# A change to a kernel

A Trainium2 kernel in raw Bass. Each change is traced through the code before it is run; then its result is given, and at the end why.

## The inputs

From the reference program:

~~~python
D_MODEL = 1024
BATCH = 1
SEQ = 1024
DEPTH = 1
DEC_BATCH = 1
DEC_SEQ = 32
PAST_LEN = 1024
CHUNK = 64
D_MIX = D_MODEL
GDN_WIDTH = D_MIX // 2
GDN_HEAD_DIM = 128
GDN_HEADS = GDN_WIDTH // GDN_HEAD_DIM
CONV_W = 4
QKV_A = 3 * GDN_WIDTH
DIFF_WIDTH = D_MIX - GDN_WIDTH
DIFF_HEAD_DIM = 64
DIFF_HEADS = DIFF_WIDTH // (2 * DIFF_HEAD_DIM)
DIFF_V_DIM = 2 * DIFF_HEAD_DIM
Q_BLOCK = 128
N_BUCKETS = 32
REL_MAX_DIST = 128
PEER_HEADS = 8
N_KEYS = 128
N_EXPERTS = N_KEYS * N_KEYS
PEER_D_KEY = 256
PEER_HALF = PEER_D_KEY // 2
PEER_TOPK = 16
PEER_BLOCK = 256
EPS = 1e-6
F32 = jnp.float32
OFF_Z = QKV_A
OFF_A = OFF_Z + GDN_WIDTH
OFF_B = OFF_A + GDN_HEADS
OFF_QB = OFF_B + GDN_HEADS
OFF_KB = OFF_QB + DIFF_WIDTH
OFF_VB = OFF_KB + DIFF_WIDTH
IN_COLS = OFF_VB + DIFF_WIDTH
kernel_name = 'hybrid_gdn_diffattn_peer_stream'
~~~

The reference program's inputs, by name, type and shape:

~~~text
x_prompt: float32 [1, 1024, 1024]
x_sample: float32 [1, 32, 1024]
c_prompt: float32 [1, 1024]
c_sample: float32 [1, 1024]
cache_k: float32 [1, 1, 1024, 4, 128]
cache_v: float32 [1, 1, 1024, 4, 128]
state_gdn: float32 [1, 1, 4, 128, 128]
state_conv: float32 [1, 1, 3, 1536]
w_ada: float32 [1, 1024, 6144]
b_ada: float32 [1, 6144]
norm1: float32 [1, 1024]
norm2: float32 [1, 1024]
w_in: float32 [1, 1024, 3592]
conv_w: float32 [1, 4, 1536]
a_log: float32 [1, 4]
dt_bias: float32 [1, 4]
gdn_onorm: float32 [1, 128]
lam_q1: float32 [1, 64]
lam_k1: float32 [1, 64]
lam_q2: float32 [1, 64]
lam_k2: float32 [1, 64]
diff_subln: float32 [1, 128]
w_out: float32 [1, 1024, 1024]
peer_wq: float32 [1, 1024, 2048]
peer_keys: float32 [1, 8, 2, 128, 128]
peer_u: float32 [1, 16384, 1024]
peer_v: float32 [1, 16384, 1024]
rel_table: float32 [32, 4]
final_norm: float32 [1024]
~~~

## The kernel

This version passes the check below. Parts that the changes do not touch are left out, as marked.

~~~python
import math
from collections import Counter
from contextlib import ExitStack
import numpy as np
import concourse.bass as bass
from concourse import mybir
FP32 = mybir.dt.float32
U32 = mybir.dt.uint32
ACT = mybir.ActivationFunctionType
ALU = mybir.AluOpType
AX = mybir.AxisListType
P = 128
D = 1024
DC = D // P
SEQ = 1024
NT = SEQ // P
NTILES = NT + 1
LS = 32
PAST = 1024
H = 4
# ... lines 21 to 23 left out
IN_COLS = QKV + REST
RZ, RA, RB, RQ, RK, RV = 0, 512, 516, 520, 1032, 1544
CONV_W = 4
EPS = 1e-6
NEG = -1e30
LAM_INIT = 0.8 - 0.6 * math.exp(-0.3 * 0)
NB = 32
WREL = 384
# ... lines 32 to 38 stand in the diff
def before(t, unit=1):
    return (t + 1) * unit
def wait_apart(eng, sem, value):
    eng.wait_ge(sem, value)
    eng.sem_inc(PASSED[eng.engine], 1)
PASSED = {}
NAMED = Counter()
def bc(ap, shape):
    return ap.to_broadcast(shape)
class Memory:
    def __init__(self, nc, ctx):
        self.nc, self.ctx, self.sems, self.open_block = nc, ctx, [], None
    def sb(self, name, shape, dt=FP32):
        return self.ctx.enter_context(self.nc.sbuf_tensor(self.named(name), shape, dt))
# ... lines 53 to 73 left out
class Apart:
    def __init__(self, nc, ctx, keeper):
        self.nc, self.ctx, self.keeper, self.sems = nc, ctx, keeper, []
    def sb(self, name, shape, dt=FP32):
        return self.ctx.enter_context(self.nc.sbuf_tensor(self.keeper.named(name), shape, dt))
# ... lines 79 to 81 left out
def condition(nc, g, d):
    with ExitStack() as ctx, Memory(nc, ctx) as m:
        GC = 512
# ... lines 85 to 89 left out
        sq = m.sb("sq", [P, D])
        VECS = 2 * DC + 48 + DC
        vecs = m.sb("vecs", [VECS, P])
        cT = m.sb("cT", [P, VECS])
        cS = m.sb("cS", [P, 2, DC])
# ... lines 95 to 102 left out
        zeroed, sumsq, mean_done, root_done = m.sem("zeroed"), m.sem("sumsq"), m.sem("mean_done"), m.sem("root_done")
        rstd_done, setup = m.sem("rstd_done"), m.sem("setup")
        PS = g["PS"]
# ... lines 106 to 119 left out
        def _(act):
# ... lines 121 to 125 left out
            def squares(n):
# ... lines 127 to 133 left out
                act.activation(sq[:, :], xall[:, b, :], ACT.Square,
                               accum_out=ms[:, (n - 1) % NTILES:(n - 1) % NTILES + 1]).then_inc(sumsq, 1)
# ... lines 136 to 141 left out
            def columns_of_w_in(n):
                cols = slice(n * GC, min((n + 1) * GC, IN_COLS))
# ... lines 144 to 158 left out
        def _(pool):
# ... lines 160 to 162 left out
            pool.affine_select(out=g["ident"][:, :], in_=g["ident"][:, :], compare_op=ALU.not_equal, fill=1.0,
                               base=0, pattern=[[-1, P]], channel_multiplier=1).then_inc(setup, 1)
# ... lines 165 to 208 left out
def project(nc, g, d):
    with ExitStack() as ctx, Memory(nc, ctx) as m:
        xt = m.sb("xt", [P, D])
        xn = m.sb("xn", [P, D])
        hT = m.sb("hT", [P, 2, DC, P])
        stage = m.sb("stage", [P, IN_COLS])
# ... lines 215 to 217 left out
        ss = m.sb("ss", [P, 8])
        rs = m.sb("rs", [P, 8])
# ... lines 220 to 226 left out
        PS = g["PS"]
        GROUPS = [(c * 512, min(512, IN_COLS - c * 512)) for c in range(8)]
# ... lines 229 to 267 left out
        def _(act):
# ... lines 269 to 285 left out
            def finish_conv(t):
# ... lines 287 to 290 left out
                for b in range(8):
                    last = act.activation(sh[:, 1, b * P:(b + 1) * P], sh[:, 0, b * P:(b + 1) * P], ACT.Square,
                                          accum_out=ss[:, b:b + 1])
# ... lines 294 to 315 left out
        def _(pe):
# ... lines 317 to 324 left out
            def products(t, p, more=True):
                pe.wait_ge(s["hT_ready"], now(t))
                for n, (c, w) in enumerate(GROUPS):
# ... lines 328 to 334 left out
                    for k in range(DC):
                        last = pe.matmul(PS[:, n % 6, 0:w], hT[:, p, k, :], g["w_in"][:, k, c:c + w], start=(k == 0), stop=(k == DC - 1))
                    last.then_inc(s["group_psum"], 1)
            transposes(0)
# ... lines 339 to 345 stand in the diff
                dve.sem_inc(s[n], 1)
            def modulate(t, p, peeled=False):
                dve.wait_ge(s["hT_psum"], now(t))
                if not peeled:
                    dve.wait_ge(s["group_psum"], NGRP * (t - 1) + 1)
                for k in range(DC):
                    last = dve.tensor_scalar(hT[:, p, k, :], PS[:, 6 + k // 4, (k % 4) * P:(k % 4 + 1) * P],
                                             g["scT"][:, t, k:k + 1], g["shT"][:, t, k:k + 1], ALU.mult, ALU.add)
                last.then_inc(s["hT_ready"], 1)
            def conv(t):
                dve.wait_ge(dma["shifted"], (3 * t + 4) * 16)
                dve.wait_ge(dma["qkv_stored"], now(t, 16))
                for j in range(3):
                    dve.tensor_tensor(sh[:, j, :], sh[:, j, :], wconv[:, j, :], ALU.mult)
                dve.tensor_tensor(stage[:, 0:QKV], stage[:, 0:QKV], wconv[:, 3, :], ALU.mult).then_inc(s["conv_start"], 1)
                dve.wait_ge(s["conv_start"], now(t))
                dve.tensor_tensor(sh[:, 0, :], sh[:, 0, :], sh[:, 1, :], ALU.add)
                dve.tensor_tensor(sh[:, 2, :], sh[:, 2, :], stage[:, 0:QKV], ALU.add).then_inc(s["conv_taps"], 1)
                dve.wait_ge(s["conv_taps"], now(t))
                dve.tensor_tensor(sh[:, 0, :], sh[:, 0, :], sh[:, 2, :], ALU.add).then_inc(s["conv_sum"], 1)
            def l2norm(t):
                dve.wait_ge(s["squares"], now(t))
                dve.tensor_scalar(ss[:, :], ss[:, :], EPS, None, ALU.add).then_inc(s["mean"], 1)
                dve.wait_ge(s["root"], now(t))
                dve.reciprocal(rs[:, :], rs[:, :]).then_inc(s["rstd"], 1)
                dve.wait_ge(s["rstd"], now(t))
                for b in range(8):
                    last = dve.tensor_scalar(sh[:, 0, b * P:(b + 1) * P], sh[:, 0, b * P:(b + 1) * P], rs[:, b:b + 1],
                                             P ** -0.5 if b < H else 1.0, ALU.mult, ALU.mult)
                last.then_inc(s["normed"], 1)
            modulate(0, 0, peeled=True)
            dve.wait_ge(once, 16 * CONV_W)
            with dve.Fori(0, LAST // 2) as j:
                for t, p in ((2 * j, 1), (2 * j + 1, 0)):
# ... lines 380 to 385 stand in the diff
    with ExitStack() as ctx, Memory(nc, ctx) as m:
        LEVELS = 7
# ... lines 388 to 420 left out
        S = m.sb("S", [P, H, P])
# ... lines 422 to 431 left out
        masks, small, gates_in, gates, gates_ps = m.sem("g_masks"), m.sem("g_small"), m.sem("g_in"), m.sem("g_gates"), m.sem("g_gps")
        act_gates, out_done = m.sem("g_actg"), m.sem("g_out")
        PS = g["PS"]
        ident, ones = g["ident"], g["ones"]
        TMAT, UMAT = 0, 1
        MASKS = 6
        def bank(b, w=H * P):
            return PS[:, b, 0:w].rearrange("p (h c) -> p h c", h=H)
        def col(x, t):
            return bc(x[:, t, :].unsqueeze(2), [P, H, P])
        def row(x, n=H):
            return bc(x.unsqueeze(1), [P, n, P])
# ... lines 444 to 446 left out
            return (LEVELS - 1) * t + l + 1
# ... lines 448 to 459 stand in the diff
            for n in dma:
                sp.sem_inc(dma[n], 16)
            rest = g["rest"]
            sp.dma_start(ab[:, :, :], rest[0:FRONT, :, RA:RQ].rearrange("t p c -> p t c")).then_inc(small, 16)
            sp.dma_start(alog[:, :], d["a_log"][0].partition_broadcast(P)).then_inc(small, 16)
            sp.dma_start(dtb[:, :], d["dt_bias"][0].partition_broadcast(P)).then_inc(small, 16)
            sp.dma_start(onorm[:, :], d["gdn_onorm"][0].partition_broadcast(P)).then_inc(small, 16)
# ... lines 467 to 494 left out
        def _(pool):
# ... lines 496 to 516 left out
            def levels(t, p):
                wait_apart(pool, s["b_ready"], now(t))
                for l in range(LEVELS):
                    for a in range(PAIRS):
                        wait_apart(pool, z_psum[a], max(1, at_level(t - 1, l)) if isinstance(t, int) else at_level(t - 1, l))
                        if l == 0:
                            wait_apart(pool, tu_ready[a], max(1, at_level(t - 1, l)) if isinstance(t, int) else at_level(t - 1, l))
                    pool.tensor_tensor(lb[:, l, :, :], bm[:, p, :, :], row(lvl[:, l, :]), ALU.mult).then_inc(s["lb_ready"], 1)
            levels(0, 0)
# ... lines 526 to 531 stand in the diff
                act.sem_inc(s[n], 1)
            for a in range(PAIRS):
                act.sem_inc(z_sb[a], 1)
            act.wait_ge(gates_in, 2)
            act.activation(sp1[:, :, :], sp1[:, :, :], ACT.Exp, scale=-1.0).then_inc(act_gates, 1)
# ... lines 537 to 543 left out
            def body(i, p, levels, state, rows):
# ... lines 545 to 589 left out
        def _(pe):
# ... lines 591 to 600 left out
            def body(i, p, levels, state, rows):
# ... lines 602 to 613 left out
                def products(l):
                    if not levels:
                        return
                    for a in range(PAIRS):
                        pe.wait_ge(z_sb[a], at_product(i, l))
                        for j in range(2):
                            u = tu[:, p, a, UMAT, j, :]
                            if l < LEVELS - 1:
                                pe.matmul(PS[:, 6 + a, j * P:(j + 1) * P], u, zz[:, a, j, :], start=True, stop=True)
                            last = pe.matmul(PS[:, 6 + a, (2 + j) * P:(3 + j) * P], zz[:, a, j, :], u, start=True, stop=True)
                        last.then_inc(w_psum[a], 1)
# ... lines 625 to 686 left out
        def _(dve):
# ... lines 688 to 712 left out
            def body(i, p, levels, state, rows):
# ... lines 714 to 797 left out
            iterations(dve, body)
# ... lines 799 to 801 left out
DIAGS = 4
GRP = 2
# ... lines 804 to 810 stand in the diff
        self.emit, self.count, self.lag, self.at = emit, count, lag, 0
    def upto(self, n):
# ... lines 813 to 825 left out
def some(eng, sem, value):
    if value > 0:
        eng.wait_ge(sem, value)
def group(t):
    return int(t == NT)
def number(t, n):
    return t * NSLOT + n
def on_dve(c):
    return c % NSLOT > 2 * LAG and any(a <= c < b and c % every == 0 for a, b, every in EVERY)
# ... lines 835 to 842 stand in the diff
        self.base, self.step = base, step
        self.KT = m.sb("KT", [P, H, min(t1, NT) * P + (LS if t1 > NT else 0)])
# ... lines 845 to 875 left out
        self.v_in = self.s["v_in"]
        self.of_head, self.of_extra = {}, {}
# ... lines 878 to 886 stand in the diff
        t = self.tile(n)
        return [range(r, min(r + 4, t + 1, NT)) for r in range(0, min(t + 1, NT), 4)] + ([range(NT, NTILES)] if t == NT else [])
# ... lines 889 to 896 left out
        d, s, t0 = self.d, self.s, self.t0
# ... lines 898 to 902 left out
    def past_loads(self, sp):
        g, d, s, t0 = self.g, self.d, self.s, self.t0
# ... lines 905 to 908 left out
        sp.dma_start(self.V[:, :, :], rest[:, :, RV:REST].rearrange("t p c -> p t c")).then_inc(s["v_in"], 16)
# ... lines 910 to 912 left out
        sp.dma_start(self.wout[:, :, :], d["w_out"][0].rearrange("(k p) c -> p k c", p=P)).then_inc(s["wout_in"], 16)
    def sync(self, sp, more=()):
        g, d, s, t0 = self.g, self.d, self.s, self.t0
        rest = g["rest"]
        tiles = range(self.t1 - t0)
        if t0:
            self.small_loads(sp)
# ... lines 920 to 926 stand in the diff
            for tl in tiles:
                yield self.at(H * tl, 24) if tl else self.at(0)
                some(sp, s["y_psum"], 2 * tl - 1)
                sp.dma_start(self.oat[:, :], g["oa_scratch"][t0 + tl]).then_inc(self.oa_in, 16)
        def residual():
            for tl in tiles:
# ... lines 933 to 935 left out
                else:
                    sp.dma_start(self.x1[0:LS, :], d["x_sample"][0]).then_inc(s["x_in"], 16)
# ... lines 938 to 964 left out
    def scalar(self, act):
        s, n_heads = self.s, self.n
        PS, KT, qz, sc, aT, mT = self.g["PS"], self.KT, self.qz, self.sc, self.aT, self.mT
# ... lines 968 to 971 left out
        def start():
            yield 10
            act.wait_ge(s["lam_dve"], 2)
            act.activation(self.lam2[:, :], self.lam2[:, :], ACT.Exp).then_inc(s["lam_act"], 1)
# ... lines 976 to 1018 left out
        def norms():
            for tl in range(self.t1 - self.t0):
# ... lines 1021 to 1024 left out
                for h in range(H):
                    last = act.activation(self.y[:, h * P:(h + 1) * P], self.ob[:, tl % 2, h, :], ACT.Square,
                                          accum_out=self.obs[:, h:h + 1])
# ... lines 1028 to 1050 left out
        PS, ident, KT, qz, sc, aT, mT = g["PS"], g["ident"], self.KT, self.qz, self.sc, self.aT, self.mT
# ... lines 1052 to 1161 left out
    def vector(self, dve):
        g, s, n_heads = self.g, self.s, self.n
        PS, sc, ls, inv = g["PS"], self.sc, self.ls, self.inv
        SK = PS[:, :, :].rearrange("p b c -> p (b c)")
        SCALE = 64 ** -0.5
        def start():
            yield 8
            dve.wait_ge(s["small"], 16 * 6)
            for j in range(2):
                last = dve.scalar_tensor_tensor(self.lamw[:, j, :], self.lamv[:, 2 * j, :], 1.0, self.lamv[:, 2 * j + 1, :], ALU.mult, ALU.mult,
                                                accum_out=self.lam2[:, j:j + 1])
                last.then_inc(s["lam_dve"], 1)
            yield 12
            dve.wait_ge(s["lam_act"], 1)
            dve.scalar_tensor_tensor(self.nlam[:, :], self.lam2[:, 1:2], -LAM_INIT, self.lam2[:, 0:1], ALU.add, ALU.subtract).then_inc(s["lam_dve"], 1)
            dve.tensor_scalar(self.subln[:, :], self.subln[:, :], 1.0 - LAM_INIT, None, ALU.mult).then_inc(s["lam_dve"], 1)
# ... lines 1178 to 1234 left out
                dve.tensor_scalar(self.obs[:, :], self.obs[:, :], 1.0 / P, EPS, ALU.mult, ALU.add).then_inc(s["mean"], 1)
# ... lines 1236 to 1239 left out
                dve.tensor_tensor(o, o, bc(self.obs[:, :].unsqueeze(2), [P, H, P]), ALU.mult).then_inc(s["normed"], 1)
# ... lines 1241 to 1265 left out
class Router:
# ... lines 1267 to 1273 left out
    def __init__(self, nc, g, d, m, stage, routes, banks=((2, 3), (4, 5), (2, 3)), streamed=False):
        self.g, self.d, self.r, self.stage, self.routes = g, d, g["route"], stage, routes
# ... lines 1276 to 1295 left out
        self.rows = m.sb("rows", [P, 2, D])
# ... lines 1297 to 1300 left out
    def first_loads(self, sp, blocks=4):
# ... lines 1302 to 1308 left out
        at = self.wq[:, b % 2, :, :] if self.streamed else self.wq[:, :, b * 512:(b + 1) * 512]
# ... lines 1310 to 1312 left out
        def at(p):
            return w0 + p * (w1 - w0) / NSLOT
# ... lines 1315 to 1357 left out
        r, q, PS = self.r, rt, self.g["PS"]
        SK = PS[:, :, :].rearrange("p b c -> p (b c)")
        def at(p):
            return w0 + p * (w1 - w0) / NSLOT
# ... lines 1362 to 1395 left out
        r, q, PS, ident = self.r, rt, self.g["PS"], self.g["ident"]
        SK = PS[:, :, :].rearrange("p b c -> p (b c)")
        def at(p):
            return w0 + p * (w1 - w0) / NSLOT
# ... lines 1400 to 1444 left out
    def route_vector(self, dve, rt, w0, w1):
        r, q, g = self.r, rt, self.g
        PS, sc, v, ix, ixf, tv, ti = g["PS"], self.sc, self.v, self.ix, self.ixf, self.tv, self.ti
# ... lines 1448 to 1452 left out
        def at(p):
            return w0 + p * (w1 - w0) / NSLOT
        yield at(4)
        dve.wait_ge(r["square"], q + 1)
        dve.tensor_scalar(self.ssr[:, :], self.ssr[:, :], 1.0 / D, EPS, ALU.mult, ALU.add).then_inc(r["mean"], 1)
# ... lines 1458 to 1563 left out
        dve.scalar_tensor_tensor(g["idx"][:, rt % HELD, :], self.ef[:, 0, :], float(P), self.ef[:, 1, :], ALU.mult, ALU.add).then_inc(r["idx_ready"], 1)
# ... lines 1565 to 1567 left out
        dve.wait_ge(r["gsum"], q + 1)
        dve.reciprocal(self.gs[:, :], self.gs[:, :]).then_inc(r["ginv"], 1)
        dve.wait_ge(r["ginv"], q + 1)
        dve.tensor_tensor(gt, gt, bc(self.gs[:, :].unsqueeze(2), [P, PH, TOPK]), ALU.mult).then_inc(r["gate_ready"], 1)
def in_psum(t):
    return t == 0 or t >= FRONT
def from_router(t):
    return FRONT <= t < NT
def kept_rows(t):
    return sum(not from_router(u) for u in range(t + 1))
class Experts:
    HBANK = 6
    def __init__(self, nc, g, d, m):
        self.g, self.d = g, d
        self.steps = [(t, 0, SLOTS[t]) for t in range(NTILES)] + [(None, 0, 0)]
        self.r = g["route"]
        names = "h2_psum taken scaled x2 square mean root rstd yn yw fold1 folded dotted gelu coef diag v_used summed x1e_in fin_in g2_in packed"
        self.f = {n: m.sem("e_" + n) for n in names.split()}
        self.h2_in = [m.sem("e_h2_in0"), m.sem("e_h2_in1")]
        self.y_out = m.sem("e_y_out")
        self.u_in = [m.sem(f"e_u_in{j}") for j in range(RU)]
        self.v_in = [m.sem(f"e_v_in{j}") for j in range(RV_)]
# ... lines 1590 to 1603 left out
    def pool(self, pool):
# ... lines 1605 to 1639 left out
        def tiles():
            yield -1
            g2_row(0)
            start_tile(0)
            for t in range(1, NTILES):
                yield number(t, 0 if group(t) else -16)
                start_tile(t)
# ... lines 1647 to 1670 left out
    def row(self, turn, parts=(), lag=0):
        emits, woven, at = [], list(parts), 0
# ... lines 1673 to 1675 left out
        for k, (t, lo, hi) in enumerate(self.steps):
            slot, flush, more = turn(k)
# ... lines 1678 to 1729 left out
        f, g, PS = self.f, self.g, self.g["PS"]
# ... lines 1731 to 1745 left out
    def vector(self, dve, k):
        t, lo, hi = self.steps[k]
        f, g, fi = self.f, self.g, k - 1
        PS = g["PS"]
# ... lines 1750 to 1770 left out
        def slot(n):
# ... lines 1772 to 1783 left out
            dve.scalar_tensor_tensor(g["ubuf"][:, c % RU, :], g["ubuf"][:, c % RU, :], 1.0, h2, ALU.mult, ALU.mult,
                                     accum_out=g["dots"][:, lo + n:lo + n + 1]).then_inc(f["dotted"], 1)
# ... lines 1786 to 1823 left out
    def folding(self, dve):
# ... lines 1825 to 1827 left out
        dve.tensor_copy(g["fold"][:, :].rearrange("p (r c) -> p r c", r=4), bc(g["fold_s"][:, :].unsqueeze(1), [P, 4, LS])).then_inc(f["fold1"], 1)
    def folded(self, pe):
        f, g, PS = self.f, self.g, self.g["PS"]
        pe.wait_ge(f["fold1"], 3)
        for c in range(2):
# ... lines 1833 to 1850 stand in the diff
        self.w = m.sb("wst", [P, 2, DC, 512])
        self.wab = m.sb("wab", [P, DC, 8])
        self.st = m.sb("st", [P, 3, 512])
        self.small = m.sb("taps_rows", [self.TAPS + CONV_W * 12, P])
        self.taps = m.sb("taps", [P, self.TAPS + CONV_W * 12])
# ... lines 1856 to 1869 stand in the diff
        self.kept = [m.sem(f"q_kept{j}") for j in range(3)]
    def at(self, k, off=0):
        return self.base + k * self.step + off
    def columns(self, c):
# ... lines 1874 to 1879 stand in the diff
        wv = d["w_in"][0].rearrange("(k p) c -> p k c", p=P)
        half = self.TAPS // 2
# ... lines 1882 to 1884 left out
        def streams():
            yield -1
            sp.dma_start(self.small[0:half, :], g["pre"][t0 * P:t0 * P + 3, :].rearrange("j (b c) -> (j b) c", c=P)).then_inc(s["small_in"], 16)
            sp.dma_start(self.small[half:2 * half, :], d["state_conv"][0, 0].rearrange("j (b c) -> (j b) c", c=P)).then_inc(s["small_in"], 16)
            sp.dma_start(self.small[2 * half:, :], d["conv_w"][0].rearrange("j (b c) -> (j b) c", c=P)).then_inc(s["small_in"], 16)
# ... lines 1890 to 1896 stand in the diff
            weights(1)
            sp.dma_start(self.wab[:, :, :], wv[:, :, QKV + RA:QKV + RQ]).then_inc(s["wab_in"], 16)
            for j in range(2, len(groups)):
                k = max(x for x, (c, _) in enumerate(self.units) if c == groups[j - 2])
                yield self.at(k, self.step / 2 + 0.3)
                sp.wait_ge(s["y_psum"], k + 1)
# ... lines 1903 to 1909 stand in the diff
                    sp.dma_start(g["rest"][t0 + i, :, a:a + 512], self.st[:, j % 3, :]).then_inc(self.kept[j % 3], 16)
        def ends():
            yield self.at(self.BLOCKS, 14)
            sp.wait_ge(s["ends_sb"], 1)
            for j, name in enumerate(("new_conv_p", "new_conv_s")):
                sp.dma_start(d[name][0, 0].rearrange("j (b c) -> (j b) c", c=P), self.ends[j * half:(j + 1) * half, :]).then_inc(s["out_stored"], 16)
        weave(Between(None, 0), streams(), kept(), ends())
        total = self.stored(len(self.units) - 1)
        for j in range(3):
            sp.wait_ge(self.kept[j], 16 * len(range(j, total, 3)))
        sp.wait_ge(s["y_sb"], len(self.units))
        sp.wait_ge(s["normed"], 8)
        sp.wait_ge(s["v_rows"], 4)
# ... lines 1923 to 1929 stand in the diff
                yield 3 + 2 * i
                t = self.t0 + i
                act.wait_ge(self.x_in[i], 16)
# ... lines 1933 to 1950 stand in the diff
                    act.activation(self.z[:, i, :, :], y.rearrange("p (h c) -> p h c", h=H), ACT.Silu).then_inc(s["y_sb"], 1)
                elif c == self.TAIL:
                    act.activation(self.ab[:, :, :], y[:, 0:8 * n].rearrange("p (t c) -> p t c", t=n), ACT.Copy).then_inc(s["y_sb"], 1)
                else:
# ... lines 1955 to 1983 stand in the diff
            act.activation(self.ends[:, :], PS[0:self.TAPS, self.TB[0], 0:P], ACT.Copy).then_inc(s["ends_sb"], 1)
# ... lines 1985 to 1991 stand in the diff
            pe.wait_ge(s["small_in"], 48)
            rows = self.TAPS + CONV_W * 12
            pe.transpose(PS[:, self.TB[0], 0:rows], self.small[:, :], ident[0:rows, 0:rows]).then_inc(s["taps_psum"], 1)
        def tiles():
            for i in range(n):
                yield 5 + 2 * i
                pe.wait_ge(s["normal"], i + 1)
                some(pe, s["hT_sb"], i)
                for k in range(DC):
                    a = self.XB[0] * 512 + k * P
                    last = pe.transpose(SK[:, a:a + P], self.xt[:, i, k * P:(k + 1) * P], ident[:, :])
                last.then_inc(s["hT_psum"], 1)
# ... lines 2004 to 2011 stand in the diff
                    pe.wait_ge(s["wab_in"], 16)
                    for x in range(n):
                        for j in range(DC):
                            last = pe.matmul(bank[:, 8 * x:8 * x + 8], self.hT[:, j, x * P:(x + 1) * P], self.wab[:, j, :], start=(j == 0), stop=(j == DC - 1))
                        if x == 1:
# ... lines 2017 to 2022 stand in the diff
                for j in range(DC):
# ... lines 2024 to 2031 stand in the diff
        def back():
            for k in range(self.BLOCKS):
                yield self.at(k, self.step / 2 + 7.2)
                pe.wait_ge(s["silu"], k + 1)
                some(pe, s["normed"], min(k - 1, 8))
                some(pe, s["v_rows"], k - 9)
# ... lines 2038 to 2046 stand in the diff
            pe.wait_ge(s["y_sb"], self.BLOCKS)
            pe.wait_ge(s["v_rows"], 4)
            pe.transpose(PS[0:self.TAPS, self.TB[0], 0:P], self.tails[:, :, :, :].rearrange("p s j b -> p (s j b)"), ident[:, :]).then_inc(s["ends_psum"], 1)
        return [taps(), tiles(), products(), back(), ends()]
    def vector(self, dve):
        g, s, n = self.g, self.s, self.n
        PS, wide = g["PS"], self.wide
# ... lines 2054 to 2061 stand in the diff
        def tiles():
            for i in range(n):
                t = self.t0 + i
                yield 7 + 2 * i
                dve.wait_ge(s["hT_psum"], i + 1)
                for k in range(DC):
                    a = self.XB[0] * 512 + k * P
                    last = dve.tensor_scalar(self.hT[:, k, i * P:(i + 1) * P], SK[:, a:a + P], g["scT"][:, t, k:k + 1], g["shT"][:, t, k:k + 1], ALU.mult, ALU.add)
                last.then_inc(s["hT_sb"], 1)
        def convolved():
            for k in range(self.BLOCKS):
                yT, acc, p = self.yT[:, k % 3, :], self.acc[:, k % 2, :], self.step / 2
# ... lines 2074 to 2079 left out
                for j in range(3):
# ... lines 2081 to 2083 left out
                    dve.scalar_tensor_tensor(acc, yT[:, j:j + wide - 3], tap(j), acc, ALU.mult, ALU.add).then_inc(s["tapped"] if j < 2 else s["sum"], 1)
                if k < 8:
                    yield self.at(k, p + 10.2)
                    dve.wait_ge(s["squares"], k + 1)
                    dve.tensor_scalar(self.ss[:, k % 2, :], self.ss[:, k % 2, :], EPS, None, ALU.add).then_inc(s["mean"], 1)
                    yield self.at(k, p + 12)
# ... lines 2090 to 2102 stand in the diff
        self.qkv, self.z, self.ab = kept
        n = self.n
        self.base, self.apart = base, apart
# ... lines 2106 to 2119 left out
        self.S = m.sb("S", [P, 2, H, P])
# ... lines 2121 to 2126 left out
        levels = sorted((self.level(i, l), i, l) for i in range(n) for l in range(self.LEVELS))
# ... lines 2128 to 2137 left out
    def bank(self, b):
        return self.g["PS"][:, b, :].rearrange("p (h c) -> p h c", h=H)
# ... lines 2140 to 2146 left out
        g, d, s, t0, n = self.g, self.d, self.s, self.t0, self.n
        rest = g["rest"]
        def start():
            yield -1
            sp.dma_start(self.alog[:, :], d["a_log"][0].partition_broadcast(P)).then_inc(s["small"], 16)
            sp.dma_start(self.dtb[:, :], d["dt_bias"][0].partition_broadcast(P)).then_inc(s["small"], 16)
            sp.dma_start(self.onorm[:, :], d["gdn_onorm"][0].partition_broadcast(P)).then_inc(s["small"], 16)
            sp.dma_start(self.tri[:, :], g["masks"][:, 0:P]).then_inc(s["masks"], 16)
            sp.dma_start(self.neg[:, :], g["masks"][:, P:2 * P]).then_inc(s["masks"], 16)
            sp.dma_start(self.lvl[:, :, :], g["masks"][:, 2 * P:(2 + self.LEVELS) * P].rearrange("p (l c) -> p l c", l=self.LEVELS)).then_inc(s["masks"], 16)
            sp.dma_start(self.S[:, 0, :, :], g["state"].rearrange("p (h c) -> p h c", h=H)).then_inc(s["state_in"], 16)
            sp.dma_start(self.S[:, 1, :, :], d["state_gdn"][0, 0].rearrange("h k v -> k h v")).then_inc(s["state_in"], 16)
# ... lines 2159 to 2242 left out
        PS, ident, ones = g["PS"], g["ident"], g["ones"]
        def start():
            yield 11
            pe.wait_ge(s["masks"], 48)
            pe.wait_ge(s["gates"], 1)
            gv = self.gw[:, :, :].rearrange("p t h -> p (t h)")
            pe.matmul(PS[:, self.A, 0:n * H], self.tri[:, :], gv, start=True, stop=True)
            pe.matmul(PS[:, self.B, 0:n * H], ones[:, :], gv, start=True, stop=True).then_inc(s["gates_ps"], 1)
# ... lines 2251 to 2315 left out
        PS, ident = g["PS"], g["ident"]
# ... lines 2317 to 2343 left out
        g, s, n, t0 = self.g, self.s, self.n, self.t0
        PS, ident = g["PS"], g["ident"]
# ... lines 2346 to 2439 left out
                dve.tensor_scalar(self.oss[:, :], self.oss[:, :], 1.0 / P, EPS, ALU.mult, ALU.add).then_inc(s["mean"], 1)
# ... lines 2441 to 2457 left out
        PS, ident = g["PS"], g["ident"]
# ... lines 2459 to 2489 left out
class Stream:
    def __init__(self, e, stages, entered):
        self.e, self.stages, self.entered = e, stages, entered
    def sync(self, sp):
        for n, (_, stage, sems) in enumerate(self.stages):
# ... lines 2495 to 2500 left out
        for n, (place, stage, _) in enumerate(self.stages):
# ... lines 2502 to 2515 left out
def stream(nc, g, d):
    with ExitStack() as ctx, Memory(nc, ctx) as m:
        e, entered = Experts(nc, g, d, m), m.sem("entered")
        stages = []
        def stage(place, make):
            with ExitStack() as own:
                apart = Apart(nc, own, m)
                stages.append((place, make(apart), apart.sems))
        stage(0, lambda m: Router(nc, g, d, m, 1, [(t, ROUTE_FROM + ROUTE_STEP * (t - 1), ROUTE_FROM + ROUTE_STEP * (t - 1) + ROUTE_LONG) for t in range(1, FRONT)]))
# ... lines 2525 to 2533 stand in the diff
        for _, s, _ in stages:
            s.experts = e
# ... lines 2536 to 2563 left out
        rows = router.wq[:, :, :, :].rearrange("p s (v k) c -> p s v (k c)", v=4)
        PS, ident = g["PS"], g["ident"]
# ... lines 2566 to 2629 left out
def build(nc, d):
    with ExitStack() as ctx:
# ... lines 2632 to 2634 left out
        g["PS"] = ctx.enter_context(nc.psum_tensor("PS", [P, 8, 512], FP32))
        g["ident"] = m.sb("ident", [P, P])
# ... lines 2637 to 2650 left out
        g["masks"] = nc.dram_tensor("masks_scratch", [P, 9 * P], FP32, kind="Internal").ap()
        g["state"] = nc.dram_tensor("state_scratch", [P, 512], FP32, kind="Internal").ap()
        g["modrows"] = nc.dram_tensor("modrows_scratch", [2, 4, D], FP32, kind="Internal").ap()
        for eng in (nc.sync, nc.vector, nc.gpsimd):
# ... lines 2655 to 2664 left out
            g["wout"] = mm.sb("wout", [P, DC, D])
            g["V"] = mm.sb("V", [P, FRONT, 512])
# ... lines 2667 to 2695 left out
~~~

## The check

Each version is built for the chip and then run in the instruction-level simulator with its race detector on. The run must end, and the outputs must be finite and agree with the reference within bounds. A version can fail by a data race, a semaphore race, a deadlock, NaN or inf, wrong values, a read of memory that it has not written, or a refusal by the build. The simulator fills memory that was never written with NaN and refuses most reads of bytes that still belong to an earlier tile. The race detector takes semaphore waits and drains, with what follows from them, as order. Queue order serves between TensorE's matmuls and transposes, except in the row-tile case below; on another engine it does not order a compute instruction's write after an earlier compute instruction's read, whatever the distance. It also counts as data races, when nothing orders them, two engines on one PSUM bank and 32-partition quadrant, reads included; two matmuls from different row tiles of one tiling mode into one bank and quadrant; and two Pool instructions in which different Q7 cores both read or both write the same 16 partitions, the cores being counted from each operand's start partition. A wait on an engine's compute instruction covers its earlier compute instructions. Most reads of SBUF or PSUM bytes last written under another tensor's name are refused, padding included.

## Change 1, to the kernel above

~~~diff
--- before.py
+++ after.py
@@ -32,7 +32,7 @@
 PH = 8
 TOPK = 16
 NSLOT = PH * TOPK
-FRONT = 5
+FRONT = 4
 LAST = FRONT - 1
 def now(t, unit=1):
     return (t + 2) * unit
@@ -339,7 +339,9 @@
             with pe.Fori(0, LAST // 2) as j:
                 products(2 * j, 0)
                 products(2 * j + 1, 1)
-            products(LAST, 0, more=False)
+            for t in range(LAST // 2 * 2, LAST):
+                products(t, t % 2)
+            products(LAST, LAST % 2, more=False)
         @block.vector
         def _(dve):
             for n in ("hT_ready", "conv_start", "conv_taps", "conv_sum", "mean", "rstd", "normed"):
@@ -380,6 +382,10 @@
                     modulate(t + 1, p)
                     conv(t)
                     l2norm(t)
+            for t in range(LAST // 2 * 2, LAST):
+                modulate(t + 1, (t + 1) % 2)
+                conv(t)
+                l2norm(t)
             conv(LAST)
             l2norm(LAST)
 def deltanet(nc, g, d):
@@ -448,12 +454,8 @@
         def iterations(eng, body):
             body(-1, 1, False, False, True)
             body(0, 0, True, False, True)
-            with eng.Fori(0, (LAST - 2) // 2) as j:
-                body(2 * j + 1, 1, True, True, True)
-                body(2 * j + 2, 0, True, True, True)
-            body(LAST - 1, 1, True, True, True)
-            body(LAST, 0, True, True, False)
-            body(LAST + 1, 1, False, True, False)
+            for t in range(1, LAST + 2):
+                body(t, t % 2, t <= LAST, True, t < LAST)
         block = m.block()
         @block.sync
         def _(sp):
@@ -526,6 +528,8 @@
             with pool.Fori(0, LAST // 2) as j:
                 levels(2 * j + 1, 1)
                 levels(2 * j + 2, 0)
+            for t in range(LAST // 2 * 2 + 1, LAST + 1):
+                levels(t, t % 2)
         @block.scalar
         def _(act):
             for n in ("exp_rows", "decay", "kT_sb", "qT_sb", "vn_sb", "o_copied", "o_squares", "o_root"):
@@ -804,7 +808,7 @@
 HELD = FRONT
 LAG = 4
 ROUTE_FROM, ROUTE_STEP, ROUTE_LONG = 4, 30.5, 52.5
-PROJECT_AT, DELTA_AT, ATTEND_AT, ROUTE_AT = 145, 292, 427, 604
+PROJECT_AT, DELTA_AT, ATTEND_AT, ROUTE_AT = 115, 223, 332, 476
 EVERY = ((PROJECT_AT, DELTA_AT, 2), (DELTA_AT, ATTEND_AT, 8), (ATTEND_AT, NSLOT * FRONT, 4))
 class Between:
     def __init__(self, emit, count, lag=0):
@@ -835,8 +839,8 @@
 class Attention:
     QKB, YB, TB, KB = 7, 6, (4, 5), (2, 3)
     KW = [P * (t + 1) for t in range(NT)] + [PAST + LS]
-    def __init__(self, nc, g, d, m, t0, t1, wout, V, base, step):
-        self.g, self.d = g, d
+    def __init__(self, nc, g, d, m, t0, t1, wout, V, base, step, pace=1.0):
+        self.g, self.d, self.pace = g, d, pace
         self.t0, self.t1, self.n = t0, t1, (t1 - t0) * H
         self.wout = m.sb("wout", [P, DC, D]) if wout is None else wout
         self.V = m.sb("V", [P, NTILES, 512]) if V is None else V
@@ -878,9 +882,9 @@
         self.blocks = t0 + (NT if t1 > NT else 0)
     def at(self, n, off=0):
         late = 2 * self.step if self.t1 > NT and n >= H * (NT - self.t0) else 0
-        return self.base + late + n * self.step + off
+        return self.base + late + n * self.step + off * self.pace
     def at_values(self, n, off):
-        return self.at(n, 3 * self.step - 5.8 + off)
+        return self.at(n, off - 5.8) + 3 * self.step
     def tile(self, n):
         return self.t0 + n // H
     def rounds(self, n):
@@ -920,7 +924,7 @@
             self.past_loads(sp)
         def queries():
             for tl in tiles[:-1]:
-                yield self.at(H * (tl + 1), -8.8 - self.step)
+                yield self.at(H * (tl + 1) - 1, -8.8)
                 sp.wait_ge(s["qk_psum"], H * (tl + 1))
                 sp.dma_start(self.qk[:, :, :], rest[t0 + tl + 1, :, RQ:RV].rearrange("p (j c) -> p j c", j=2)).then_inc(s["qk_in"], 16)
         def gdn_rows():
@@ -1833,18 +1837,19 @@
             last = pe.matmul(PS[:, 2 + c, :], g["fold"][:, :], g["h2e"][:, NT % 2, c * 512:(c + 1) * 512], start=True, stop=True)
         last.then_inc(f["folded"], 1)
 class Projection:
-    XB, YB, TB = (2, 3), (4, 5, 2, 3), (6, 7)
-    BLOCKS, GROUPS, ZED, TAIL = 12, 3, 3, 4
+    XB, YB, TB = (2, 3), ((4, 5), (2, 3)), (6, 7)
+    BLOCKS, GROUPS, ZED, TAIL, SAMPLE = 12, 3, 3, 4, 8
     TAPS = 2 * (CONV_W - 1) * 12
     def __init__(self, nc, g, d, m, t0, base, total, kept):
         self.g, self.d, self.t0, self.n = g, d, t0, NTILES - t0
         n = self.n
         self.rows, self.z, self.ab = kept
         self.units = [(b // 4, b) for b in range(self.BLOCKS)] + [(self.ZED, i) for i in range(n)]
-        self.units += [(self.TAIL, 0)] + [(c, i) for c in (5, 6, 7) for i in range(n)]
+        self.units += [(self.SAMPLE, c) for c in range(3)] + [(self.TAIL, 0)] + [(c, i) for c in (5, 6, 7) for i in range(n)]
         self.base, self.step = base, (total - base - 10) / len(self.units)
         self.long = (n - 1) * P
         self.cols = self.long + LS
+        self.half = self.cols // 2
         self.wide = self.cols + 2 * (CONV_W - 1)
         self.xt = self.rows[:, :, :, :, :].rearrange("p t j h c -> p t (j h c)")[:, :, 0:D]
         self.hT = m.sb("hT", [P, DC, n * P])
@@ -1856,14 +1861,16 @@
         self.yT = m.sb("yT", [P, 3, self.wide])
         self.acc = m.sb("accT", [P, 2, self.wide - 3])
         self.cT = m.sb("cT2", [P, 2, self.long])
-        self.cS = m.sb("cS2", [P, 2, P])
+        self.cS = m.sb("cS2", [P, self.BLOCKS, LS])
         self.tails = m.sb("tails", [P, 2, CONV_W - 1, 12])
-        self.ends = m.sb("ends", [self.TAPS, P])
-        self.sq = m.sb("sqp", [P, n, P])
-        self.ss = m.sb("ssp", [P, 2, n])
-        self.rs = m.sb("rsp", [P, 2, n])
+        self.ends = self.small[0:self.TAPS, :]
+        self.ss = m.sb("ssp", [P, 2, n - 1])
+        self.rs = m.sb("rsp", [P, 2, n - 1])
+        self.sqs = self.acc[0:LS, :, 0:H * P].rearrange("p c (h x) -> p c h x", h=H) if self.wide > H * P else m.sb("sqs", [LS, 2, H, P])
+        self.sss = m.sb("sss", [LS, 2, H])
+        self.rss = m.sb("rss", [LS, 2, H])
         names = ("zeroed small_in taps_psum taps_sb normal hT_psum hT_sb y_psum y_sb tapped sum silu t_psum squares mean root rstd normed v_rows "
-                 "wab_in ends_psum ends_sb out_stored")
+                 "s_squares s_mean s_root s_rstd wab_in ends_psum ends_sb out_stored")
         self.s = {x: m.sem("q_" + x) for x in names.split()}
         self.w_in = [m.sem(f"q_w_in{j}") for j in range(2)]
         self.x_in = [m.sem(f"q_x_in{i}") for i in range(n)]
@@ -1874,6 +1881,8 @@
         return c * 512 if c < self.TAIL else QKV + RQ + (c - 5) * 512
     def stored(self, k):
         return max(0, k - self.units.index((5, 0)) + 1)
+    def bank(self, k):
+        return self.g["PS"][:, self.YB[k % 2][0], :]
     def sync(self, sp):
         g, d, s, t0, n = self.g, self.d, self.s, self.t0, self.n
         groups = [0, 1, 2, 3, 5, 6, 7]
@@ -1890,7 +1899,7 @@
             for i in range(n - 1):
                 sp.dma_start(self.xt[:, i, :], d["x_prompt"][0, (t0 + i) * P:(t0 + i + 1) * P, :]).then_inc(self.x_in[i], 16)
             weights(0)
-            sp.wait_ge(s["zeroed"], 2)
+            sp.wait_ge(s["zeroed"], 1)
             sp.dma_start(self.xt[0:LS, n - 1, :], d["x_sample"][0]).then_inc(self.x_in[n - 1], 16)
             yield self.at(0, 1)
             sp.wait_ge(s["hT_psum"], n)
@@ -1903,7 +1912,7 @@
                 weights(j)
         def kept():
             for k, (c, i) in enumerate(self.units):
-                if c > self.TAIL:
+                if self.TAIL < c < self.SAMPLE:
                     yield self.at(k, self.step / 2 + 1.7)
                     sp.wait_ge(s["y_sb"], k + 1)
                     j, a = self.stored(k) - 1, self.columns(c) - QKV
@@ -1923,7 +1932,7 @@
         sp.wait_ge(s["out_stored"], 32)
     def scalar(self, act):
         g, s, n = self.g, self.s, self.n
-        PS, long = g["PS"], self.long
+        PS, long, half = g["PS"], self.long, self.half
         halos = self.taps[:, 0:self.TAPS].rearrange("p (s j b) -> p s j b", s=2, j=3)
         def normal():
             for i in range(n):
@@ -1933,18 +1942,22 @@
                 act.activation(self.xt[:, i, :], self.xt[:, i, :], ACT.Copy, scale=g["rstd1"][:, t:t + 1]).then_inc(s["normal"], 1)
         def products():
             for k, (c, i) in enumerate(self.units):
+                if c == self.SAMPLE:
+                    yield from sample(k, i)
+                    continue
                 yield self.at(k, self.step / 2 + 1.5)
                 act.wait_ge(s["y_psum"], k + 1)
-                y = PS[:, self.YB[k % 4], :]
+                y, y2 = (PS[:, b, :] for b in self.YB[k % 2])
                 if c < self.GROUPS:
                     yT = self.yT[:, k % 3, :]
                     if k == 0:
                         act.wait_ge(s["taps_sb"], 1)
                     some(act, s["sum"], k - 2)
-                    act.activation(yT[:, 3:3 + long], y[:, 0:long], ACT.Copy)
-                    act.activation(yT[:, 6 + long:6 + long + LS], y[:, long:long + LS], ACT.Copy)
-                    act.activation(self.tails[:, 0, :, k], y[:, long - 3:long], ACT.Copy)
-                    act.activation(self.tails[:, 1, :, k], y[:, long + LS - 3:long + LS], ACT.Copy)
+                    act.activation(yT[:, 3:3 + half], y[:, 0:half], ACT.Copy)
+                    act.activation(yT[:, 3 + half:3 + long], y2[:, 0:long - half], ACT.Copy)
+                    act.activation(yT[:, 6 + long:6 + long + LS], y2[:, long - half:half], ACT.Copy)
+                    act.activation(self.tails[:, 0, :, k], y2[:, long - half - 3:long - half], ACT.Copy)
+                    act.activation(self.tails[:, 1, :, k], y2[:, half - 3:half], ACT.Copy)
                     act.activation(yT[:, 0:3], halos[:, 0, :, k], ACT.Copy)
                     act.activation(yT[:, 3 + long:6 + long], halos[:, 1, :, k], ACT.Copy).then_inc(s["y_sb"], 1)
                 elif c == self.ZED:
@@ -1955,29 +1968,46 @@
                     j = self.stored(k) - 1
                     some(act, self.kept[j % 3], 16 * (j // 3))
                     act.activation(self.st[:, j % 3, :], y, ACT.Copy).then_inc(s["y_sb"], 1)
+        def sample(k, c):
+            bank = self.bank(k)
+            yield self.at(k, 1.5)
+            act.wait_ge(s["y_psum"], k + 1)
+            if c == 2:
+                act.activation(self.rows[0:LS, n - 1, c, :, :], bank[0:LS, :].rearrange("p (h c) -> p h c", h=H), ACT.Copy).then_inc(s["y_sb"], 1)
+                return
+            for h in range(H):
+                last = act.activation(self.sqs[:, c, h, :], bank[0:LS, h * P:(h + 1) * P], ACT.Square, accum_out=self.sss[:, c, h:h + 1])
+            last.then_inc(s["s_squares"], 1)
+            yield self.at(k, 2.4)
+            act.wait_ge(s["s_mean"], c + 1)
+            act.activation(self.rss[:, c, :], self.sss[:, c, :], ACT.Sqrt, scale=float(P) if c == 0 else 1.0).then_inc(s["s_root"], 1)
+            yield self.at(k, 3.4)
+            act.wait_ge(s["s_rstd"], c + 1)
+            for h in range(H):
+                last = act.activation(self.rows[0:LS, n - 1, c, h, :], bank[0:LS, h * P:(h + 1) * P], ACT.Copy, scale=self.rss[:, c, h:h + 1])
+            last.then_inc(s["y_sb"], 1)
         def convolved():
             for k in range(self.BLOCKS):
                 acc, bank = self.acc[:, k % 2, :], PS[:, self.TB[k % 2], :]
                 yield self.at(k, self.step / 2 + 5.6)
                 act.wait_ge(s["sum"], k + 1)
                 some(act, s["t_psum"], k - 1)
-                if k == 0:
-                    act.wait_ge(s["zeroed"], 2)
+                some(act, s["mean"], min(k - 1, 8))
                 act.activation(self.cT[:, k % 2, :], acc[:, 0:long], ACT.Silu)
-                act.activation(self.cS[:, k % 2, 0:LS], acc[:, 3 + long:3 + long + LS], ACT.Silu).then_inc(s["silu"], 1)
+                act.activation(self.cS[:, k, :], acc[:, 3 + long:3 + long + LS], ACT.Silu).then_inc(s["silu"], 1)
                 yield self.at(k, self.step / 2 + 9)
                 act.wait_ge(s["t_psum"], k + 1)
                 if k < 8:
                     some(act, s["root"], k)
-                    for i in range(n):
-                        last = act.activation(self.sq[:, i, :], bank[:, i * P:(i + 1) * P], ACT.Square, accum_out=self.ss[:, k % 2, i:i + 1])
+                    for i in range(n - 1):
+                        last = act.activation(self.cT[:, k % 2, i * P:(i + 1) * P], bank[:, i * P:(i + 1) * P], ACT.Square, accum_out=self.ss[:, k % 2, i:i + 1])
                     last.then_inc(s["squares"], 1)
                     yield self.at(k, self.step / 2 + 11)
                     act.wait_ge(s["mean"], k + 1)
                     some(act, s["normed"], k - 1)
                     act.activation(self.rs[:, k % 2, :], self.ss[:, k % 2, :], ACT.Sqrt, scale=float(P) if k < 4 else 1.0).then_inc(s["root"], 1)
                 else:
-                    act.activation(self.rows[:, :, 2, k % 4, :], bank.rearrange("p (t c) -> p t c", t=n), ACT.Copy).then_inc(s["v_rows"], 1)
+                    act.activation(self.rows[:, 0:n - 1, 2, k % 4, :], bank[:, 0:long].rearrange("p (t c) -> p t c", t=n - 1), ACT.Copy).then_inc(s["v_rows"], 1)
         def ends():
             yield self.at(self.BLOCKS, 11)
             act.wait_ge(s["ends_psum"], 1)
@@ -1985,7 +2015,7 @@
         return [normal(), products(), convolved(), ends()]
     def tensor(self, pe):
         g, s, n = self.g, self.s, self.n
-        PS, ident = g["PS"], g["ident"]
+        PS, ident, half = g["PS"], g["ident"], self.half
         SK = PS[:, :, :].rearrange("p b c -> p (b c)")
         def taps():
             yield 4
@@ -2004,8 +2034,8 @@
         def products():
             for k, (c, i) in enumerate(self.units):
                 yield self.at(k)
-                bank = PS[:, self.YB[k % 4], :]
-                some(pe, s["y_sb"], k - 3)
+                bank = self.bank(k)
+                some(pe, s["y_sb"], k - 1)
                 if k == 0:
                     pe.wait_ge(s["hT_sb"], n)
                 if c == self.TAIL:
@@ -2017,6 +2047,12 @@
                             yield self.at(k, self.step / 2)
                     last.then_inc(s["y_psum"], 1)
                     continue
+                if c == self.SAMPLE:
+                    pe.wait_ge(s["silu"], 4 * i + 4)
+                    for h in range(H):
+                        last = pe.transpose(bank[0:LS, h * P:(h + 1) * P], self.cS[:, 4 * i + h, :], ident[:, :])
+                    last.then_inc(s["y_psum"], 1)
+                    continue
                 order = c if c < self.TAIL else c - 1
                 if i == (4 * c if c < self.GROUPS else 0):
                     pe.wait_ge(self.w_in[order % 2], 16 * (order // 2 + 1))
@@ -2024,8 +2060,9 @@
                     if j in (2, 4, 6):
                         yield self.at(k, self.step * j / 8)
                     if c < self.GROUPS:
-                        last = pe.matmul(bank[:, 0:self.cols], self.w[:, order % 2, j, i % 4 * P:(i % 4 + 1) * P], self.hT[:, j, 0:self.cols],
-                                         start=(j == 0), stop=(j == DC - 1))
+                        for x, b in enumerate(self.YB[k % 2]):
+                            last = pe.matmul(PS[:, b, 0:half], self.w[:, order % 2, j, i % 4 * P:(i % 4 + 1) * P], self.hT[:, j, x * half:(x + 1) * half],
+                                             start=(j == 0), stop=(j == DC - 1))
                     else:
                         last = pe.matmul(bank, self.hT[:, j, i * P:(i + 1) * P], self.w[:, order % 2, j, :], start=(j == 0), stop=(j == DC - 1))
                 last.then_inc(s["y_psum"], 1)
@@ -2038,9 +2075,8 @@
                 if k == 0:
                     pe.wait_ge(s["taps_sb"], 1)
                 bank = PS[:, self.TB[k % 2], :]
-                for i in range(n):
-                    rows = self.cT[:, k % 2, i * P:(i + 1) * P] if i < n - 1 else self.cS[:, k % 2, :]
-                    last = pe.transpose(bank[:, i * P:(i + 1) * P], rows, ident[:, :])
+                for i in range(n - 1):
+                    last = pe.transpose(bank[:, i * P:(i + 1) * P], self.cT[:, k % 2, i * P:(i + 1) * P], ident[:, :])
                 last.then_inc(s["t_psum"], 1)
         def ends():
             yield self.at(self.BLOCKS, 9.5)
@@ -2054,8 +2090,7 @@
         SK = PS[:, :, :].rearrange("p b c -> p (b c)")
         def start():
             yield 0.5
-            dve.memset(self.xt[:, n - 1, :], 0.0).then_inc(s["zeroed"], 1)
-            dve.memset(self.cS[:, :, :], 0.0).then_inc(s["zeroed"], 1)
+            dve.memset(self.rows[:, n - 1, :, :, :], 0.0).then_inc(s["zeroed"], 1)
             yield 6
             dve.wait_ge(s["taps_psum"], 1)
             dve.tensor_copy(self.taps[:, :], PS[:, self.TB[0], 0:self.TAPS + CONV_W * 12]).then_inc(s["taps_sb"], 1)
@@ -2090,13 +2125,22 @@
                     dve.wait_ge(s["root"], k + 1)
                     dve.reciprocal(self.rs[:, k % 2, :], self.rs[:, k % 2, :]).then_inc(s["rstd"], 1)
                     dve.wait_ge(s["rstd"], k + 1)
-                    dve.tensor_tensor(self.rows[:, :, k // 4, k % 4, :], PS[:, self.TB[k % 2], :].rearrange("p (t c) -> p t c", t=n),
-                                      bc(self.rs[:, k % 2, :].unsqueeze(2), [P, n, P]), ALU.mult).then_inc(s["normed"], 1)
-        return [start(), tiles(), convolved()]
+                    dve.tensor_tensor(self.rows[:, 0:n - 1, k // 4, k % 4, :], PS[:, self.TB[k % 2], 0:self.long].rearrange("p (t c) -> p t c", t=n - 1),
+                                      bc(self.rs[:, k % 2, :].unsqueeze(2), [P, n - 1, P]), ALU.mult).then_inc(s["normed"], 1)
+        def sample():
+            for c in range(2):
+                k = self.units.index((self.SAMPLE, c))
+                yield self.at(k, 2)
+                dve.wait_ge(s["s_squares"], c + 1)
+                dve.tensor_scalar(self.sss[:, c, :], self.sss[:, c, :], EPS, None, ALU.add).then_inc(s["s_mean"], 1)
+                yield self.at(k, 3)
+                dve.wait_ge(s["s_root"], c + 1)
+                dve.reciprocal(self.rss[:, c, :], self.rss[:, c, :]).then_inc(s["s_rstd"], 1)
+        return [start(), tiles(), convolved(), sample()]
 class Delta:
     A, B, C, Z, W = 2, 3, 4, 5, (6, 7)
     LEVELS = 7
-    HOP = 1.2
+    HOP = 0.95
     LEVEL = 4 * HOP
     def __init__(self, nc, g, d, m, t0, base, apart, kept):
         self.g, self.d, self.t0, self.n = g, d, t0, NTILES - t0
@@ -2525,9 +2569,9 @@
         with ExitStack() as both:
             late = Apart(nc, both, m)
             kept = (late.sb("rows_kept", [P, NTILES - FRONT, 3, H, P]), late.sb("z_kept", [P, NTILES - FRONT, H, P]), late.sb("ab_kept", [P, NTILES - FRONT, 8]))
-            stage(PROJECT_AT, lambda m: Projection(nc, g, d, m, FRONT, 14, 154, kept))
-            stage(DELTA_AT, lambda m: Delta(nc, g, d, m, FRONT, 15, 21.6, kept))
-        stage(ATTEND_AT, lambda m: Attention(nc, g, d, m, FRONT, NTILES, None, None, 17, 7.0))
+            stage(PROJECT_AT, lambda m: Projection(nc, g, d, m, FRONT, 16, 116, kept))
+            stage(DELTA_AT, lambda m: Delta(nc, g, d, m, FRONT, 15, 13.5, kept))
+        stage(ATTEND_AT, lambda m: Attention(nc, g, d, m, FRONT, NTILES, None, None, 16, 4.8, 0.68))
         steady = range(FRONT, NTILES)
         stage(0, lambda m: Router(nc, g, d, m, 2, [(t, max(ROUTE_AT + 5, number(t - 1, 4)), number(t, 0)) for t in steady]))
         e.router = stages[-1][1]
~~~

### Trace

1. Hunks in order.
- `FRONT` 5→4, so `LAST` 3, `HELD` 4.
- `project`: tails after the `Fori` on PE and DVE (`hT` parity).
- `deltanet`: `iterations` unrolled; Pool `levels` gets a tail (`bm` parity).
- Stage places 115/223/332/476.
- `Attention`: `pace`; `at`, `at_values`, the `queries` yield.
- `Projection`: `YB` pairs (4,5),(2,3); `SAMPLE` units; `half`; `cS` per block; `ends` inside `small`; `sqs` inside `acc`; squares into `cT`; new `s_*` semaphores; `zeroed` counts 1.
- `Delta`: `HOP` 0.95, apart 13.5.
- Stage arguments.

2. Does odd `LAST` lose a tile in `project`? `Fori(0, 1)` gives `products(0,0)`, `products(1,1)`; the tail gives `products(2,0)`; last is `products(3,1)`. DVE: peeled `modulate(0,0)`, loop `modulate(1,1)` and `modulate(2,0)`, tail `modulate(3,1)`, then `conv(3)`. Parities agree. The ACT and SP loops there are left out.

3. `iterations`: before, LAST=4: -1, 0, 1, 2, 3 (rows True), 4 (rows False), 5 (levels False). Now t=1..4: t=3 has levels True, rows False; t=4 levels False. Same form. Pool: `levels(0,0)`, (1,1), (2,0), tail range(3,4) gives `levels(3,1)`. The int form yields `max(1, at_level(t - 1, l))`, the plain value for t≥1. Closed.

4. Projection shapes: n=5, long=512, cols=544, half=272, wide=550. An unsplit 544-column output would exceed the 512 fp32 columns of a bank (the Trainium skill's PSUM page), hence the split. Copies: yT[3:275] from y[0:272]; yT[275:515] from y2[0:240]; yT[518:550] from y2[240:272]. Tails y2[237:240] and y2[269:272]. Halos 0:3 and 515:518. All 550 columns are written once. Each bank has its own start and stop, so neither group clears the other's bits.

5. Bank reuse: unit k waits `y_sb` k-1, so unit k-2, the same pair, is evacuated. k=0 uses 4,5; k=1 uses 2,3, which `tiles` used, but `hT_sb` ≥ 5 at k=0 means DVE has read them. k=2 waits for 1. The last, k=35, waits for 34. Units: 12+5+3+1+15=36; `(5,0)` is index 21, `stored(35)`=15, matching 15 stores over three slots.

6. `cT` as junk for the squares: does ACT overwrite what PE reads? The squares follow `t_psum` k+1, and PE had waited `silu` k+1. The next silu on that half, k+2, waits `mean` ≥ k+1, which DVE raises after unit k's squares. k=8 asks 7, k=9 asks 8, k=10 and 11 ask 8; the last squares are unit 7's. Ordered.

7. `cS[:, k, :]` is written once per block, 32 columns; the sample transpose reads [128, 32] into `bank[0:32, 128 columns]` with a 128×128 identity. PE waits `silu` 4, 8, 12. All 32 columns exist, so dropping the memset leaves no unwritten byte. The removed ACT wait on `zeroed` guarded only that memset.

8. `sqs` lies in `acc[0:32, :, 0:512]`. ACT writes it after its own silu reads of `acc`, and queue order does not serve. Step is (116-16-10)/36=2.5. PE's `back` for k=11 is placed at 16+27.5+8.45=51.95 and waits `silu` 12; the first sample transpose is at 58.5. The ACT sample waits `y_psum` 18, which therefore follows all silu reads. Closed by `pe.wait_ge(s["silu"], k + 1)` ahead of it in the PE queue.

9. Sample statistics: `s_squares` → DVE adds EPS → `s_mean` → Sqrt → `s_root` → reciprocal → `s_rstd` → scaled copy. Counts c+1 match one increment each. Q gets `scale=float(P)` before the reciprocal, giving P^-0.5 as in the prompt rows. `y_sb` rises once for each sample unit, including c=2. The next occupant of that bank waits for it.

10. Rows of the sample tile: DVE zeros 1536 elements, SP waits `zeroed` 1, x lands on partitions 0–31, ACT scales. Partitions 32–127 stay zero for q, k and v. The new ACT writes cover 0–31 for c=0,1,2, after PE has read `xt` (through `hT_sb`, then `y_psum`). The final `y_sb` wait of 36 covers them for Delta.

11. `ends` in `small`: 72 of 120 rows. PE read `small` before `ends_psum`, so ACT's write is ordered. PE's `ends` at 55.5 waits `v_rows` 4, placed on ACT at 53.75. Good.

12. Does the shorter step deadlock the weave? ACT `convolved` is one generator, so silu k comes no earlier than root k-1: 2.5k+9.75. DVE taps of k come no earlier than its norm k-1, 2.5k+10.75. PE `back` k is placed at 2.5k+8.45 and waits for both. ACT product k+3, at 2.5k+10.25, comes after silu k, so PE's later matmul is not needed first. Product k on ACT waits `sum` k-2, whose taps sit behind norm k-4 at 2.5k+3.25 against the wait at 2.5k+2.75; root k-4 is at 2.5k+2.25, already issued. No cycle within the stage. Whether an expert slot falls between the positions depends on left-out rings; `LAG = 4` gives some slack.

13. Delta: two tiles are 27 apart, seven times `LEVEL` is 26.6; before, 43.2 against 33.6. Levels of i and i+2 still do not overlap, but, counted so, slack falls from 9.6 to 0.4. Whether a two-deep buffer is released after that is in left-out lines.

14. Attention: pace 0.68 against 4.8/7=0.686 roughly keeps relative order. `at_values` leaves 3·step unscaled; with pace 1 it equals the old value. `queries` at n-1 drops `late` for the last tile; its wait, `qk_psum` 16, is unchanged, so only the issue comes earlier. The last head starts at 16+91.2+9.6=116.8, and the last places come about 26 later, inside 144.

15. Places: the last projection store is near 115+106.5=221.5, before 223. ROUTE_AT stays 36 slots before NSLOT·FRONT. `idx` slot t%4 is refilled for tile 4 from 481, after tile 0's 128 slots. The SBUF total cannot be formed.

16. Nothing printed breaks. The riskiest new access is `sqs` over `acc`, closed by PE's `silu` wait. What remains is a possible deadlock in the tightened Delta or weave schedule, then space. A pass is forecast.

Verdict before the run: it passes the check (chance of passing: 66 in 100).

### Result

The version failed with a data race.

~~~text
PsumBankConflict: PSUM bank conflict (core 0): DVE READ(PS) and the earlier PE WRITE(PS) both use PSUM bank 6, partitions 0-31, and nothing orders them: the earlier instruction is PE instruction #2054 and engine DVE is only synchronized with PE instructions through #2043.
Prior Instruction I-19366 :  PE Matmult wait:S[q_small_in]>=48 out=[dt.float32@PS_set+3072:[[4096, 128], [1, 120]]] in=[dt.float32@ident_set:[[128, 120], [1, 120]], dt.float32@taps_rows_set:[[128, 120], [1, 128]]] start_tensor_calc=True stop_tensor_calc=True is_transpose=True tile_size=(128, 128) tile_position=(0, 0)  update:S[q_taps_psum]++1
Current Instruction I-26787 : DVE TensorScalarPtr wait:S[e_u_in3]>=384 out=[dt.float32@ubuf_set+3072:[[5120, 128], [1, 1024]], dt.float32@dots_set+118:[[128, 128], [1, 1]]] in=[dt.float32@ubuf_set+3072:[[5120, 128], [1, 1024]], 1, dt.float32@PS_set+3072:[[4096, 128], [1, 1024]]] op0=AluOpType.mult reverse0=False op1=AluOpType.mult reverse1=False apply_transpose=False is_tensor_scalar_addr=False is_scalar_tensor_tensor=True is_tensor_tensor_scan=False negate_second_output=False  update:S[e_dotted]++1
~~~

## Trying a fix

DVE's instruction is an expert product: it writes column 118 of `dots` and reads h2 over banks 6 and 7. `in_psum(0)` keeps tile 0's h2 at `HBANK = 6` through slot 127. PE's instruction is the taps transpose into `TB[0]`, also bank 6. It waits only `small_in` 48, and `yield 4` places it at 119 now that `PROJECT_AT` is 115; at 145 it came at 149. That constant set the fault off. The taps need another bank until tile 0's products end. `YB[0][0]`, bank 4, is idle from the router's last window, ending at 117.5, until product 0 at 131. Other writes to `TB` begin near 139.45, behind DVE's convolution sums, and `Attention` ends before tile 4, so they stay. Moving one scratch result keeps the new schedule.

~~~diff
--- before.py
+++ after.py
@@ -2022,5 +2022,5 @@
             pe.wait_ge(s["small_in"], 48)
             rows = self.TAPS + CONV_W * 12
-            pe.transpose(PS[:, self.TB[0], 0:rows], self.small[:, :], ident[0:rows, 0:rows]).then_inc(s["taps_psum"], 1)
+            pe.transpose(PS[:, self.YB[0][0], 0:rows], self.small[:, :], ident[0:rows, 0:rows]).then_inc(s["taps_psum"], 1)
         def tiles():
             for i in range(n):
@@ -2094,5 +2094,5 @@
             yield 6
             dve.wait_ge(s["taps_psum"], 1)
-            dve.tensor_copy(self.taps[:, :], PS[:, self.TB[0], 0:self.TAPS + CONV_W * 12]).then_inc(s["taps_sb"], 1)
+            dve.tensor_copy(self.taps[:, :], PS[:, self.YB[0][0], 0:self.TAPS + CONV_W * 12]).then_inc(s["taps_sb"], 1)
         def tiles():
             for i in range(n):
~~~

Bank 6 stays with tile 0. Product 0 may overwrite bank 4 because its `hT_sb` wait covers DVE's earlier taps copy at position 6. The router's earlier reads of bank 4 are likely covered by the stage entry behind `small_in`, which rests on left-out lines. No count or allocation changes. The larger risk is a second fault that the stop near slot 118 hid: Delta's thin slack, the sample rows, or a left-out assumption about `FRONT`. Chance of passing: 66 in 100.

The patched version deadlocked.

~~~text
DeadlockException: Deadlock detected!
simulate(): machine quiescent with 12 timeline(s) still parked — deadlock:
  Core 0: DVE waits for an instruction of its own.
  The program has branches, so an instruction said to be still to come may never run.
  Core 0: DVE is stuck at I-27836 (TensorTensor, kernel.py:2440): d_r_ready (Sem150) is 0 and must be >= 1. DVE I-27890 (TensorTensor, kernel.py:2474) would add 1, but comes 31 instructions after this wait, on the same engine; 4 more instructions would add to it.
  Core 0: PL is stuck at I-7266 (RegisterMove, just before kernel.py:1639): e_dotted (Sem247) is 268 and must be >= 269. DVE I-27840 (TensorScalarPtr, kernel.py:1788) would add 1, but comes 2 instructions after I-27836, where DVE is stuck; 787 more instructions would add to it.
  Core 0: SP is stuck at I-4856 (DMACopy, kernel.py:2208): d_o_done (Sem136) is 0 and 
~~~

### A second try, on top of the first

The first fault is gone: the bank 6 conflict no longer shows, and a second one that it hid does. DVE holds both ends of `d_r_ready`: it waits for 1 at line 2440 while its own first increment comes 31 instructions later. `d_o_done` is 0 too, so tile 0 is unfinished. Five increments match five tiles, so the waiter is likely tile 2's preparation reusing a two-deep buffer. Tile 2 starts 2 × `apart` after tile 0, whose levels take 27 × `HOP`: 43.2 against 32.4 before, 27 against 25.65 now. `HOP` 0.95 with 13.5 set it off. A repair can restore that gap inside the stage's 109 slots. `apart` was 18 × `HOP`; `HOP` 0.8 with 14.4 restores that ratio. Keeping 0.95 at that ratio would need 17.1, whose levels end at about 118.

~~~diff
--- before.py
+++ after.py
@@ -2141,5 +2141,5 @@
     A, B, C, Z, W = 2, 3, 4, 5, (6, 7)
     LEVELS = 7
-    HOP = 0.95
+    HOP = 0.8
     LEVEL = 4 * HOP
     def __init__(self, nc, g, d, m, t0, base, apart, kept):
@@ -2571,5 +2571,5 @@
             kept = (late.sb("rows_kept", [P, NTILES - FRONT, 3, H, P]), late.sb("z_kept", [P, NTILES - FRONT, H, P]), late.sb("ab_kept", [P, NTILES - FRONT, 8]))
             stage(PROJECT_AT, lambda m: Projection(nc, g, d, m, FRONT, 16, 116, kept))
-            stage(DELTA_AT, lambda m: Delta(nc, g, d, m, FRONT, 15, 13.5, kept))
+            stage(DELTA_AT, lambda m: Delta(nc, g, d, m, FRONT, 15, 14.4, kept))
         stage(ATTEND_AT, lambda m: Attention(nc, g, d, m, FRONT, NTILES, None, None, 16, 4.8, 0.68))
         steady = range(FRONT, NTILES)
~~~

The gap between tile 0's last level and tile 2's first becomes 28.8 - 21.6 = 7.2, and tiles are again 4.5 levels apart. The last level ends at 15 + 57.6 + 9 + 21.6 = 103.2, before the former 103.65, so the tail keeps its room. Offsets that scale with `HOP` keep the passing order; a fixed left-out offset above the new gap would still deadlock. Attention and the later router have not yet been reached. Chance of passing: 57 in 100.

The patched version passed the check.

The run confirms both repairs together in the simulator, not on a chip: the conflict and the deadlock are cured, with no wait added. The second patch was not tested alone. Bank 4's idleness and tile 2's two-deep buffer were guesses at left-out lines. The wait at line 2440 and its release are not printed either, so the passing run supports the spacing as the cause of the deadlock without showing which access waited. The second patch only moves places, and what margin they need is not shown. "restore that gap" overstates: the patch gives 7.2, not 10.8, and restores only the ratio of 18. It gives up change 1's `HOP` 0.95 and `apart` 13.5.

## Why change 1 failed

Two engines may not touch one PSUM bank and quadrant unordered: this stands in the check and on the Trainium skill's PSUM page. The transpose itself waits only for `small_in`, before the change and after it. Its later place, after tile 0's 128 slots, must have put it behind waits in left-out lines that covered DVE's reads, since a place alone orders nothing between two engines. The page says that overlap on a chip raises an error and corrupts reads. Even without overlap, the transpose overwrites row columns that tile 0's remaining slots need. Not run on a chip.

The second rule is that of a queue: an engine that waits for a count which only increments later in its own instruction stream can complete can never reach them. For pieces woven from different generators, their positions decide that order on DVE. The wider distance between tiles two apart probably kept it before the change; the lines that would show this are left out.

The trace in hindsight. Step 15 stopped short: "Places: the last projection store is near 115+106.5=221.5, before 223." That figure is right, but the step tested Projection's end against the next stage, and never Projection's start against the end of tile 0's slots. Step 1 listed 115 but named no bank it could newly meet. Step 5 traced only banks 2 to 5, and step 11 took `ends` without its bank. No step set `TB` = (6, 7) against the experts' `HBANK = 6`, although `in_psum`, the places and the wait in `taps()` are printed.

Step 13 had the place of the second fault: "slack falls from 9.6 to 0.4", with the release of a two-deep buffer left open. It should have weighed more, since nothing printed showed that 0.4 was enough. By step 13's count the patched version has 6.4.

Step 16's "Nothing printed breaks" is false, and so is its claim that the riskiest new access is `sqs` over `acc`. Its remaining risk, a deadlock in the tightened Delta schedule, was real; the first conflict hid it.

To carry over. When a change moves a stage's start earlier in a woven schedule, compare the new start with the end of every tile whose row is held in PSUM banks that the stage writes, including rows kept there by conditions such as `t == 0`, or find the wait that orders the two. When it also packs the stage tighter, treat slack that shrinks to almost nothing as an open risk of deadlock until the buffer's release is seen.
